# A change to a kernel

A Trainium2 kernel in Tile. Each change is traced through the code before it is run; then its result is given, and at the end why.

## The inputs

From the reference program:

~~~python
D_MODEL = 1024
BATCH = 1
SEQ = 512
DEPTH = 2
CHUNK = 64
Q_BLOCK = 128
HEAD_DIM = 128
N_MIX_HEADS = D_MODEL // HEAD_DIM
MIX_WIDTH = N_MIX_HEADS * HEAD_DIM
A_HEADS = N_MIX_HEADS // 2
B_HEADS = N_MIX_HEADS - A_HEADS
C_HEADS = N_MIX_HEADS // 2
D_HEADS = N_MIX_HEADS - C_HEADS
A_HALF = HEAD_DIM // 2
A_W = A_HEADS * HEAD_DIM
B_W = B_HEADS * HEAD_DIM
C_W = C_HEADS * HEAD_DIM
D_W = D_HEADS * HEAD_DIM
CONV_W = 4
ROPE_THETA = 10000.0
RMS_EPS = 1e-6
PLE_DIM = 256
N_GROUPS = 4
EXPERTS_PER_GROUP = 4
N_EXPERTS = N_GROUPS * EXPERTS_PER_GROUP
TOP_K_IN_GROUP = 2
EXPERT_FF = D_MODEL // 2
EVEN_SPLITS = (A_W, A_W, A_W, B_W, B_W, B_W, B_W, B_HEADS, B_HEADS)
ODD_SPLITS = (C_W, C_W, C_W, C_W, C_HEADS, C_HEADS, D_W, D_W, D_W, D_HEADS)
EVEN_IN = sum(EVEN_SPLITS)
ODD_IN = sum(ODD_SPLITS)
kernel_name = 'hybrid_chunk_causal_trunk'
_first_inputs = setup_inputs
_narrow_inputs = setup_inputs
~~~

The reference program's inputs, by name, type and shape:

~~~text
x: float32 [1, 512, 1024]
p: float32 [2, 1, 512, 256]
norm_mix: float32 [2, 1024]
norm_ffn: float32 [2, 1024]
norm_final: float32 [1024]
ab_w_in: float32 [1, 1024, 3592]
ab_w_out: float32 [1, 1024, 1024]
a_lam_q1: float32 [1, 64]
a_lam_k1: float32 [1, 64]
a_lam_q2: float32 [1, 64]
a_lam_k2: float32 [1, 64]
a_subln: float32 [1, 128]
b_conv: float32 [1, 4, 1024]
b_igate_bias: float32 [1, 4]
b_fgate_bias: float32 [1, 4]
b_norm: float32 [1, 128]
cd_w_in: float32 [1, 1024, 3596]
cd_w_out: float32 [1, 1024, 1024]
c_conv: float32 [1, 4, 1536]
c_a_log: float32 [1, 4]
c_dt_bias: float32 [1, 4]
c_norm: float32 [1, 128]
d_fgate_bias: float32 [1, 4]
moe_w_group: float32 [2, 1024, 4]
moe_b_group: float32 [2, 4]
moe_w_router: float32 [2, 1024, 16]
moe_b_router: float32 [2, 16]
moe_w_gate: float32 [2, 16, 1024, 512]
moe_w_up: float32 [2, 16, 1024, 512]
moe_w_down: float32 [2, 16, 512, 1024]
ple_w_gate: float32 [2, 1024, 1024]
ple_w_proj: float32 [2, 256, 1024]
~~~

## The kernel

This version passes the check below. Parts that the changes do not touch are left out, as marked.

~~~python
import math
from contextlib import ExitStack
import concourse.bass as bass
import concourse.tile as tile
from concourse import mybir
from concourse._compat import with_exitstack
F32 = mybir.dt.float32
F32R = mybir.dt.float32r
BF = mybir.dt.bfloat16
I32 = mybir.dt.int32
AF = mybir.ActivationFunctionType
OP = mybir.AluOpType
AX = mybir.AxisListType
S = 512
DM = 1024
T = 4
KD = 8
NH = 4
HD = 128
NE = 16
FF = 512
EPS = 1e-6
NEG = -1e30
NX = 7
C_ID, C_IOTA, C_I16, C_E128, C_ONE, C_PIDX, C_GLOB = 0, 128, 256, 272, 288, 289, 296
C_MT, C_CH, C_LT, C_SEL, C_LOAD = 296, 424, 552, 680, 392
C_MN, C_COS, C_SIN, C_EVEN = 688, 1200, 1712, 1536
C_BAND, C_MP, C_MS, C_ODD, C_END = 2224, 3120, 3248, 1152, 3376
P_SUB, P_BN, P_CN, P_CB, P_CC, P_GE, P_GO, P_GN, P_END = 0, 1, 2, 3, 35, 83, 86, 89, 105
LAST = 0
EARLY, AFTER = 4, 4
RINGS = (1, 1, 1, 1, 0, 0, 0, 2, 2, 2, 3, 2, 2, 2)
HB, XB, SB = 2, 2, 1
RAW, SPLIT, LOW, MORE = 3, 4, 4, 6
PRE = 1
MS = {mybir.EngineType.PE, mybir.EngineType.DVE, mybir.EngineType.Activation}
ALL = [mybir.EngineType.PE, mybir.EngineType.DVE, mybir.EngineType.Activation, mybir.EngineType.Pool, mybir.EngineType.SP]
SG = 3
HS = 2, 1, 1, 1
PLE = """pj 0 0;pg;pj 0 1;pj 0 2;pj 0 3;pg;pj 1 0;pj 1 1;pj 1 2;y 0;load 1;pg;pj 1 3;T 0;pg;y 1;
gate 0 0;T 1;ts 0 0;y 2;act 0 0;gate 0 1 0 6;T 2;gate 0 1 6 8;ts 0 1;y 3;load 2;tt 0 0;act 0 1;gate 0 2 0 6;T 3;gate 0 2 6 8;ts 0 2;tt 0 1;act 0 2;gate 0 3;pg;pg;pg;pg;
gate 1 0;ts 0 3;tt 0 2;act 0 3;gate 1 1;ts 1 0;tt 0 3;act 1 0;gate 1 2;ts 1 1;tt 1 0;act 1 1;gate 1 3;ts 1 2;tt 1 1;act 1 2;ts 1 3;tt 1 2;act 1 3;tt 1 3"""
DOWN = [(f, nh) for f in range(4) for nh in range(2)], [(f, nh) for nh in range(2) for f in range(4)]
XE, XK = 5, 3
RAWA = (0, 1, 2, 0, 1, 2, 0, 1)
RB = {"v": 4, "w": 8, "c0": 10, "c1": 10}
ODD_ORDER = ["C0", "C1", "V", "D0", "C2", "D1", "C3", ("C0", "C1"), "D2", ("D0", "C2"), "D3", ("D1", "C3"), ("D2", "D3")]
EVEN_OUT = [(0, 1, 2, 3), (4, 5, 6, 7)]
def _head(name):
    return int(name[1]) + (NH if name[0] == "D" else 0)
def _outs(heads):
    return [("out", nh, heads[i], heads[i + 1]) for nh in range(2) for i in range(0, len(heads), 2)]
def _layer_units(layer):
    if layer == 0:
# ... lines 55 to 60 left out
        for heads in EVEN_OUT:
            u += _outs(heads)
    else:
        u = [("gates", 1)]
        for o in ODD_ORDER:
            if o == "V":
                u += [("T", 8, k) for k in range(4)]
            elif isinstance(o, tuple):
                u += _outs([_head(n) for n in o])
            else:
                u += [("F", i, int(o[1])) for i in ((0, 1, 2, 3) if o[0] == "C" else (6, 7))]
    if len(u) % 2:
        u += [("pad",)]
    for e in range(NE + 1):
        u += [(m, e, k) if e < NE else ("pad",) for m in ("gate", "up") for k in range(4)]
        u += [("down", e - 1, k) if e else ("pad",) for k in range(4)]
    u += [("pp", 0), ("p", layer), ("pp", 1)]
    for nh in range(2):
        u += [("pg", nh, k) for k in range(4)]
    return u + [("pad",)]
UNITS = _layer_units(0) + _layer_units(1)
PADS = [0]
for c in range(len(UNITS) // 2):
    PADS.append(PADS[-1] + (UNITS[2 * c] == UNITS[2 * c + 1] == ("pad",)))
FIRST = [[i for i, u in enumerate(UNITS) if u == ("gate", 0, 0)][l] // 2 for l in range(2)]
@with_exitstack
def tile_hybrid_trunk(ctx, tc, x, wst, gains, small, lam, rwt, cst, out, stop=None):
    nc = tc.nc
    def pool_(name, bufs, **k):
        return tc.tile_pool(name=name, bufs=bufs, reuse_waits="tile", **k)
    const = ctx.enter_context(pool_("const", 1))
    st = ctx.enter_context(pool_("st", 2))
    dram = ctx.enter_context(tc.tile_pool(name="dram", bufs=1, space=bass.MemoryType.DRAM))
# ... lines 94 to 99 left out
    h = const.tile([128, T, DM], F32, name="h")
    sm = const.tile([128, P_END], F32, name="sm")
    cs = const.tile([128, C_GLOB], F32, name="cs")
    ident = cs[:, C_ID:C_ID + 128]
    iota = cs[:, C_IOTA:C_IOTA + 128]
    epsc = const.tile([128, 1], F32, name="epsc")
    nc.vector.memset(epsc, EPS)
    onesb = const.tile([128, 128], BF, name="onesb")
    nc.vector.memset(onesb, 1.0)
    identb = const.tile([128, 128], BF, name="identb")
    maskc = const.tile([128, 128], BF, name="maskc")
    maskq = const.tile([128, 128], BF, name="maskq")
    ltri = const.tile([128, 128], BF, name="ltri")
    sel = const.tile([36, NH], F32R, name="sel")
    oner = const.tile([128, 1], F32R, name="oner")
    class W:
        psum = turned = None
        banks = {}
        ring = ""
        pos = 0
        next = 0
        loaded = {}
        more = None
# ... lines 123 to 128 left out
    def transposed(cx):
        xtp = cx.enter_context(pool_("xt", 1))
        xt[:] = [xtp.tile([128, KD, S], F32R, name="xt" + i) for i in "hl"]
    def banks(cx, **n):
        W.psum = cx.enter_context(pool_("psum", 1, space=bass.MemoryType.PSUM))
        W.banks = n
        W.ring = "w"
    def pm(shape):
        return W.psum.tile(shape, F32, name="m", bufs=W.banks["m"])
    def pw(shape):
        n = W.ring if W.ring in W.banks else "w"
        return W.psum.tile(shape, F32, name=n, bufs=W.banks[n])
    def gain_bc(i, eng=None):
        g = gp.tile([128, DM], F32, name="gbc")
        (eng or nc.sync).dma_start(out=g, in_=gains[i:i + 1, :].to_broadcast([128, DM]))
        return g
    def load(src, eng=None, pool=None, c=None):
        ring = pool or rawp
        if W.rings and not pool:
            ring = W.rings[RINGS[(c - W.base - PADS[c]) % len(RINGS)]]
        r = ring.tile([128, 2, 1024], F32, name="raw")
        (eng or nc.sync).dma_start(out=r, in_=src)
        return r
    def split(src, a=None, place=None):
        hi, lo = place or [wp.tile([128, 1024], F32R, name=n) for n in ("whi", "wlo")]
        if place:
            src = src.rearrange("p (k c) -> p k c", c=hi.shape[2])
        nc.scalar.copy(hi, src)
        nc.vector.tensor_sub(lo, src, hi.bitcast(F32))
        if a:
            return (hi.rearrange("p (a b) -> p a b", a=a), lo.rearrange("p (a b) -> p a b", a=a))
        return hi, lo
    def ahead(eng=None, pool=None):
        c = W.next
        if 2 * c >= len(UNITS):
            return
        W.loaded[c] = load(wst[c], eng, pool, c)
        W.next += 1
    def load_x(t):
        nc.sync.dma_start(out=h[:, t, :], in_=x[t * 128:(t + 1) * 128, :])
# ... lines 169 to 176 left out
    nc.vector.tensor_copy(oner, cs[:, C_ONE:C_ONE + 1])
    def unit(kind, a=None, place=None):
        while UNITS[W.pos][0] == "pad":
            W.pos += 1
        assert UNITS[W.pos][0] == kind, (UNITS[W.pos], kind)
        c, half = divmod(W.pos, 2)
        if c not in W.loaded:
            W.next = c
            ahead()
        W.pos += 1
        return split(W.loaded[c][:, half, :], a, place=place)
    def mm3(ps, l, r, start, stop):
        mm(ps, l[0], r[0], start=start, stop=False)
        mm(ps, l[0], r[1], start=False, stop=False)
        mm(ps, l[1], r[0], start=False, stop=stop)
    def norm_scale(t, xn, r):
        ss = st.tile([128, 2], F32, name="nss", bufs=4)
        act(xn, h[:, t, :], AF.Square, accum_out=ss[:, 0:1])
        act(ss[:, 1:2], ss[:, 0:1], AF.Ln, bias=epsc, scale=1.0 / DM)
        act(r, ss[:, 1:2], AF.Exp, scale=-0.5)
    def norm_tile(t, gbc, xn):
        r = st.tile([128, 1], F32, name="nsr", bufs=4)
        norm_scale(t, xn, r)
        stt(xn, h[:, t, :], r, gbc, op0=OP.mult, op1=OP.mult)
        return xn
    def to_T(src, t, *halves):
        for half in halves or range(2):
            ps = pw([128, 4, 128])
            for d in range(4):
                k = 4 * half + d
                nc.tensor.transpose(ps[:, d, :], src[:, k * 128:(k + 1) * 128], ident)
            o = (slice(None), slice(4 * half, 4 * half + 4), slice(t * 128, (t + 1) * 128))
            nc.scalar.copy(xt[0][o], ps)
            last = nc.vector.tensor_sub(xt[1][o], ps, xt[0][o].bitcast(F32))
        return last
    def proj_f(w, parts=1):
        ps = pm([128, S])
        for i in range(parts):
            c = slice(i * S // parts, (i + 1) * S // parts)
            for k in range(KD):
                mm3(ps[:, c], (w[0][:, k, :], w[1][:, k, :]), (xt[0][:, k, c], xt[1][:, k, c]), k == 0, k == KD - 1)
        return ps
    def proj_t(emit):
        ps = [pm([128, 512]) for _ in range(T)]
        for i in range(4):
            w = unit("T", 2)
            for t in range(T):
                c = slice(t * 128, (t + 1) * 128)
                for j in range(2):
                    k = 2 * i + j
                    mm3(ps[t], (xt[0][:, k, c], xt[1][:, k, c]), (w[0][:, j, :], w[1][:, j, :]), k == 0, k == 7)
        for t in range(T):
            emit(t, ps[t])
    def values(v):
        def emit(t, ps):
            for n in range(NH):
                nc.scalar.copy(v[n][:, t, :HD], ps[:, n * 128:(n + 1) * 128])
        proj_t(emit)
    def conv_silu(tmp, ps, wcol, o, scale=1.0):
        acc = tmp()
        act(acc, ps, AF.Copy, scale=sm[:, wcol + 3:wcol + 4])
        for j in range(1, 4):
            stt(acc[:, j:], ps[:, :S - j], sm[:, wcol + 3 - j:wcol + 4 - j], acc[:, j:], op0=OP.mult, op1=OP.add)
        e = tmp()
        nc.gpsimd.tensor_scalar(e, acc, -80.0, None, op0=OP.max)
        act(e, e, AF.Exp, scale=-1.0)
        act(e, e, AF.Ln, bias=1.0)
        act(e, e, AF.Exp, scale=-1.0)
        stt(o, acc, scale, e, op0=OP.mult, op1=OP.mult)
    def rows_split(r, rows):
        nc.vector.memset(r.bitcast(F32), 0.0)
        nc.scalar.copy(r[0:4, :], rows)
        nc.vector.tensor_sub(r[32:36, :], rows, r[0:4, :].bitcast(F32))
    def bcast(rows, n):
        ps = pw([128, S])
        mm(ps, sel[:, n:n + 1].to_broadcast([36, 128]), rows, start=True, stop=True)
        return ps
    def log_sigmoid_rows(r4, ps, r0, bias):
        f, a = r4(), r4()
        ts(f, ps[r0:r0 + 4, :], bias, None, op0=OP.add)
        ts(a, f, -1.0, None, op0=OP.mult)
        tt(a, a, f, op=OP.max)
        act(a, a, AF.Exp, scale=-1.0)
        act(a, a, AF.Ln, bias=1.0)
        stt(f, f, 0.0, a, op0=OP.min, op1=OP.subtract)
        return f, a
    def cols_of(c, rows):
        ps = pw([128, T, NH])
        for t in range(T):
            nc.tensor.transpose(ps[:, t, :], rows[:, t * 128:(t + 1) * 128], ident[:4, :4])
        nc.vector.tensor_copy(c, ps)
    def mean_ln(tmp, src, scale):
        sq, hi, lo = tmp(), tmp(F32R), tmp(F32R)
        act(sq, src, AF.Square)
        nc.scalar.copy(hi, sq)
        tt(lo, sq, hi.bitcast(F32), op=OP.subtract)
        ps = pw([128, S])
        one = oner.to_broadcast([128, 128])
        mm(ps, one, hi, start=True, stop=False)
        mm(ps, one, lo, start=False, stop=True)
        l = tmp()
        act(l, ps, AF.Ln, bias=epsc, scale=scale)
        return l
    def out_proj(mix):
        m = len(mix)
        for nh in range(2):
            w = [unit("out", 2) for _ in range(m // 2)]
            for t in range(T):
                c = slice(t * 128, (t + 1) * 128)
                ps = pm([128, 512])
                for j in range(m):
                    x_, w_ = mix[j], w[j // 2]
                    mm3(ps, (x_[0][:, c], x_[1][:, c]), (w_[0][:, j % 2, :], w_[1][:, j % 2, :]), j == 0, j == m - 1)
                r = slice(nh * 512, (nh + 1) * 512)
                tt(h[:, t, r], h[:, t, r], ps, op=OP.add)
    def softmax_block(p, ps, n):
        nm = st.tile([128, 4], F32, name="nm", bufs=6)
        nc.vector.reduce_max(nm[:, 0:1], ps[:, :n], axis=AX.X)
        ts(nm[:, 1:2], nm[:, 0:1], -1.0, None, op0=OP.mult)
        act(p[:, :n], ps[:, :n], AF.Exp, bias=nm[:, 1:2], accum_out=nm[:, 2:3])
        nc.vector.reciprocal(nm[:, 3:4], nm[:, 2:3])
        return p, nm[:, 3:4]
    def put_T(wt, p, i):
        ps = pw([128, 4, 128])
        for j in range(i + 1):
            nc.tensor.transpose(ps[:, j, :], p[:, j * 128:(j + 1) * 128], ident)
        nc.scalar.copy(wt[:, :i + 1, i * 128:(i + 1) * 128], ps[:, :i + 1, :])
    def put_Tj(wt, p, i):
        ps = pw([128, 4, 128])
        for j in range(i + 1):
            nc.tensor.transpose(ps[:, j, :], p[:, j * 128:(j + 1) * 128], ident)
        for j in range(i + 1):
            nc.scalar.copy(wt[j][:, i * 128:(i + 1) * 128], ps[:, j, :])
    def pv(v, wt):
        o = pw([128, S])
        for j in range(T):
            w = wt[j] if isinstance(wt, list) else wt[:, j]
            mm(o[:, j * 128:], v[:, j, :HD], w[:, j * 128:], start=(j == 0), stop=(j == T - 1))
        return o
    yrow = dram.tile([(NE + NX) * 128, DM], F32, name="yrow")
    xrow = dram.tile([S, DM], F32, name="xrow")
    def norm_T(xn, g):
        for t in range(T):
            last = to_T(norm_tile(t, g, xn()), t)
        return last
    def masks(pool):
        c2 = pool.tile([128, C_LOAD], F32, name="c2", bufs=1)
        nc.sync.dma_start(out=c2, in_=cst[:, C_MT:C_MT + C_LOAD])
        nc.vector.tensor_copy(maskq, c2[:, 0:128])
        nc.vector.tensor_copy(maskc, c2[:, 128:256])
        nc.vector.tensor_copy(ltri, c2[:, 256:384])
        nc.vector.tensor_copy(sel, c2[:36, 384:384 + NH])
    def finish(pool, src, bufs=7):
        hi = pool.tile([128, S], F32R, name="mixh", bufs=bufs)
        lo = pool.tile([128, S], F32R, name="mixl", bufs=bufs)
        nc.scalar.copy(hi, src)
        nc.vector.tensor_sub(lo, src, hi.bitcast(F32))
        return hi, lo
    banks(ctx, m=4, w=4)
    def even_mixer():
        with ExitStack() as cx:
            transposed(cx)
            with pool_("np", 4) as np_:
                turned = norm_T(lambda: np_.tile([128, DM], F32, name="xn"), gain)
# ... lines 341 to 343 left out
            tmp = lambda d=F32: mp.tile([128, S], d, name="tmp", bufs=8)
            ce = mp.tile([128, C_EVEN], F32, name="ce", bufs=1)
# ... lines 346 to 349 left out
            acol = mp.tile([128, T, NH], F32, name="acol", bufs=1)
            ecol = mp.tile([128, T, NH], F32, name="ecol", bufs=1)
            mrs = mp.tile([36, S], F32R, name="mrs", bufs=1)
            lmb = st.tile([128, 4], F32, name="lmb", bufs=1)
            sgain = st.tile([128, 1], F32, name="sgain", bufs=1)
            nlam = lmb[:, 2:3]
            lm = mp.tile([128, 4, 64], F32, name="lm", bufs=1)
            nc.sync.dma_start(out=lm, in_=lam[None].to_broadcast([128, 4, 64]))
            lmt = mp.tile([128, 2, 64], F32, name="lmt", bufs=1)
# ... lines 359 to 366 left out
            va = [mp.tile([128, T, HD + 1], F32, name="v", bufs=6) for _ in range(NH)]
# ... lines 368 to 390 left out
            def rotated():
                qk = mp.tile([128, 2, S], F32, name="qk")
                for i in range(2):
                    ps = proj_f(unit("F", 8))
                    act(qk[:, i, :], ps, AF.Copy, scale=0.125 if i == 0 else 1.0)
                sw = mp.tile([128, 2, S], F32, name="sw", bufs=1)
                for q in range(4):
                    nc.gpsimd.dma_start(out=sw[q * 32:(q + 1) * 32], in_=qk[(q ^ 1) * 32:(q ^ 1) * 32 + 32])
                nc.gpsimd.tensor_tensor(sw, sw, sinb, op=OP.mult)
                tt(qk, qk, cosb, op=OP.mult)
                tt(qk, qk, sw, op=OP.add)
                return qk
            qkn = rotated()
            for n in range(NH):
# ... lines 405 to 407 left out
                wt = mp.tile([128, 4, S], F32, name="wt", bufs=1)
                def logits(i):
                    nk = 128 * (i + 1)
                    pr = []
                    for m in range(2):
                        ps = pw([128, S])
                        r = slice(64 * m, 64 * m + 64)
                        mm(ps[:, :nk], qk[r, 0, i * 128:(i + 1) * 128], qk[r, 1, :nk], start=True, stop=False)
                        mm(ps[:, nk - 128:nk], identb, maskc, start=False, stop=True)
                        pr.append(softmax_block(tmp(), ps, nk))
                    return pr
                nxt = logits(0)
                for i in range(T):
# ... lines 421 to 424 left out
                    c1 = st.tile([128, 1], F32, name="c1", bufs=4)
# ... lines 426 to 434 left out
            vb = [mp.tile([128, T, HD + 1], F32, name="v", bufs=6) for _ in range(NH)]
# ... lines 436 to 438 left out
            og = mp.tile([128, T, 512], F32, name="og", bufs=1)
# ... lines 440 to 444 left out
            def convolved(n):
                qk = mp.tile([128, 2, S], F32, name="qk")
                q, k = qk[:, 0, :], qk[:, 1, :]
                conv_silu(tmp, proj_f(unit("F", 8)), P_CB + 4 * n, q)
                conv_silu(tmp, proj_f(unit("F", 8)), P_CB + 4 * (NH + n), k, HD ** -0.5)
                return q, k
            nxt = convolved(0)
            for n in range(NH):
# ... lines 453 to 458 left out
                at = mp.tile([128, 4, S], F32, name="wt", bufs=1)
# ... lines 460 to 471 left out
                dn = st.tile([128, 2, T], F32, name="dn")
# ... lines 473 to 492 left out
                hi = xp.tile([128, S], F32R, name="mixh", bufs=7)
                lo = xp.tile([128, S], F32R, name="mixl", bufs=7)
# ... lines 495 to 499 left out
    def odd_mixer():
        with ExitStack() as cx:
            xp = cx.enter_context(pool_("xp", 2))
            mp = cx.enter_context(pool_("mp", 2))
            tmp = lambda d=F32: mp.tile([128, S], d, name=W.ring, bufs=RB[W.ring])
            co = mp.tile([128, C_ODD], F32, name="co", bufs=1)
# ... lines 506 to 512 left out
            bcol = mp.tile([128, T, NH], F32, name="bcol", bufs=1)
            betc = mp.tile([128, T, NH], F32, name="betc", bufs=1)
            ktc = mp.tile([128, T, NH], F32, name="ktc", bufs=1)
            brs = mp.tile([36, S], F32R, name="brs", bufs=1)
            crs = mp.tile([36, S], F32R, name="crs", bufs=1)
# ... lines 518 to 520 left out
            ea = st.tile([4, 1], F32, name="ea", bufs=1)
# ... lines 522 to 546 left out
            def mixer_c(o_, n):
# ... lines 548 to 559 left out
                dc = st.tile([128, 2, T], F32, name="dc")
# ... lines 561 to 636 left out
                for c in range(T):
# ... lines 638 to 643 left out
                    if c < T - 1:
                        ps = pw([128, 128])
                        mm(ps, blk(kd, c), blk(u, c), start=True, stop=True)
                        s2 = mp.tile([128, 128], F32, name="state")
# ... lines 648 to 668 left out
                def logits(i):
                    nk = 128 * (i + 1)
                    ps = pw([128, S])
                    mm(ps[:, :nk], q[:, i * 128:nk], k[:, :nk], start=True, stop=False)
                    mm(ps[:, :nk], sel[:, n:n + 1].to_broadcast([36, 128]), crs[:, :nk], start=False, stop=False)
                    mm(ps[:, nk - 128:nk], identb, maskq, start=False, stop=True)
                    return ps
# ... lines 676 to 697 left out
    def moe(cx, low, layer):
        raw = gp.tile([128, KD + 1, 20], F32, name="rw")
# ... lines 700 to 703 left out
        W.more = cx.enter_context(pool_("more", MORE, side="right"))
        kx = low.enter_context(pool_("kx", 1, side="right"))
        cw = kp_.tile([128, 2, T], F32, name="cw")
        rowi = kp_.tile([128, 2, T], I32, name="rowi")
        exi = kp_.tile([1, 8], I32, name="exi")
        exf = kp_.tile([1, 8], F32, name="exf")
        rs = kp_.tile([128, T], F32, name="rs")
        rb = kp_.tile([128, 20], F32, name="rb")
        toki = kp_.tile([128, NE], I32, name="toki")
        tokx = kp_.tile([128, NX], I32, name="tokx")
        slot = kp_.tile([128, 2, T], F32, name="slot")
        wx = kp_.tile([128, 2, 2, T, NX], BF, name="wx")
        W.rings = rawp, lowp, W.more, late
        W.base = FIRST[layer] - PADS[FIRST[layer]]
        stock = [c for c in range(FIRST[layer], FIRST[layer] + len(RINGS) + 6) if UNITS[2 * c] != ("pad",)][:len(RINGS)]
        def fetch(cs_, eng):
            for c in cs_:
                W.loaded[c] = load(wst[c], eng, c=c)
        fetch(stock[:EARLY], nc.gpsimd)
        eh = kx.tile([128, 2, KD, 128], F32R, name="eh")
        el = kx.tile([128, 2, KD, 128], F32R, name="el")
        def split_x(e, src):
            for half in range(2):
                ps = pw([128, 4, 128])
                for d in range(4):
                    k = 4 * half + d
                    nc.tensor.transpose(ps[:, d, :], src[:, k * 128:(k + 1) * 128], ident)
                o = (slice(None), e % 2, slice(4 * half, 4 * half + 4))
                W.turned = nc.scalar.copy(eh[o], ps)
                nc.vector.tensor_sub(el[o], ps, eh[o].bitcast(F32))
        def xpart(e, k):
            return eh[:, e % 2, k, :], el[:, e % 2, k, :]
        def gather(idx):
            xg = kx.tile([128, DM], F32, name="xg", bufs=XB)
            ins = nc.gpsimd.indirect_dma_start(out=xg, out_offset=None, in_=xrow,
                                               in_offset=bass.IndirectOffsetOnAxis(ap=idx, axis=0))
            return xg, ins
        def tokens(at, w, n, wh):
            tp = pw([128, n])
            tt(wh, iota[:, None, None, :].to_broadcast([128, 2, T, 128]),
               at[:, :, :, None].to_broadcast([128, 2, T, 128]), op=OP.is_equal)
            for t in range(T):
                for j in range(2):
                    for m in range(2):
                        mm(tp, wh[:, j, t, :], w[:, j, m, t, :], start=(t + j + m == 0), stop=(t == T - 1 and j + m == 2))
            return tp
        with ExitStack() as rx:
# ... lines 751 to 753 left out
            rw = rp.tile([128, KD, 40], F32R, name="rws")
            nc.vector.tensor_copy(rb, raw[:, KD, :])
            wg = rp.tile([128, KD, 20], F32, name="wg")
# ... lines 757 to 762 left out
            for i in range(2):
                pair = W.more.tile([128, 2, 1024], F32, name="raw")
# ... lines 765 to 767 left out
            rl = rp.tile([40, S], F32, name="rl")
# ... lines 769 to 787 left out
            lg = rp.tile([128, T, 20], F32, name="lg")
# ... lines 789 to 793 left out
            def first_max(v, n, name, one):
                m = rp.tile([128, n], F32, name=name + "m")
                nc.vector.reduce_max(m, v, axis=AX.X)
                b = lambda a: a[:, :, None].to_broadcast([128, n, 4])
                ii = i4.to_broadcast([128, n, 4])
                o = rp.tile([128, n, 4], F32, name=name + "o")
                tt(o, v, b(m), op=OP.is_equal)
                tt(o, o, ii, op=OP.mult)
                f = rp.tile([128, n], F32, name=name + "f")
                nc.vector.tensor_reduce(f, o, axis=AX.X, op=OP.min)
                tt(one, ii, b(f), op=OP.is_equal)
                return m
            oa = rp.tile([128, T, 5, 4], F32, name="oa")
# ... lines 807 to 809 left out
            ev = rp.tile([128, T, 4, 4], F32, name="ev")
            o2 = rp.tile([128, T, 4, 4], F32, name="o2")
# ... lines 812 to 815 left out
            ob = rp.tile([128, T, NE], BF, name="ob")
            ob4 = ob.rearrange("p t (g e) -> p t g e", g=4)
            os_ = rp.tile([128, T, 4, 4], F32, name="os")
            tt(os_, oa[:, :, 1:5, :], o2, op=OP.add)
            tt(ob4, os_, gb, op=OP.mult)
            o12 = rp.tile([128, 2, T, NE], F32, name="o12")
# ... lines 822 to 830 left out
            wb = rp.tile([128, 2, 2, T, NE], BF, name="wb")
# ... lines 832 to 836 left out
            om = rp.tile([128, 2, T, NE], F32, name="om", bufs=3)
            pos = rp.tile([128, 2, T], F32, name="pos")
            tt(om, o12, bj(pp[:, :T, :]), op=OP.mult)
            nc.vector.reduce_sum(pos, om, axis=AX.X)
            listed = nc.vector.tensor_copy(toki, tokens(pos, wb, NE, rp.tile([128, 2, T, 128], BF, name="wh")))
# ... lines 842 to 848 left out
            tot = rp.tile([128, NE], F32, name="tot")
            nc.vector.tensor_copy(tot, pp[:, T, :])
            ext = rp.tile([128, 2, NE], F32, name="ext")
# ... lines 852 to 856 left out
            xe = rp.tile([1, 8, NE], F32, name="xe")
# ... lines 858 to 863 left out
            rb = rp.tile([128, NE], F32, name="rb")
            tt(rb, ext[:, 1, :], ext[:, 0, :], op=OP.subtract)
            ts(rb, rb, 128.0, -128.0, op0=OP.mult, op1=OP.add)
            sums = rp.tile([128, 2, 2, T], F32, name="sums")
            for i, a in enumerate((e128, rb)):
                om = rp.tile([128, 2, T, NE], F32, name="om", bufs=3)
                tt(om, o12, a[:, None, None, :].to_broadcast([128, 2, T, NE]), op=OP.mult)
                nc.vector.reduce_sum(sums[:, i], om, axis=AX.X)
            over = rp.tile([128, 2, T], F32, name="over")
            xloc = rp.tile([128, 2, T], F32, name="xloc")
            rowf = rp.tile([128, 2, T], F32, name="rowf")
# ... lines 875 to 882 left out
            eqx = rp.tile([128, 2, T, NX], F32, name="eqx")
# ... lines 884 to 886 left out
            ge = rp.tile([128, 2, T, NX], F32, name="ge")
# ... lines 888 to 896 left out
            pt = rp.tile([128, T, 4], F32, name="pt")
            m12 = rp.tile([128, 2, T], F32, name="m12")
# ... lines 899 to 903 left out
            ptop = rp.tile([128, T], F32, name="ptop")
            nc.vector.reduce_sum(ptop, pt, axis=AX.X)
            nc.vector.reciprocal(ptop, ptop)
            ee = rp.tile([128, T], F32, name="ee")
            tt(ee, m12[:, 1], m12[:, 0], op=OP.subtract)
            act(ee, ee, AF.Exp)
            er = rp.tile([128, T], F32, name="er")
# ... lines 911 to 914 left out
        with pool_("wk", 2) as wk:
            def rows_of(e, dtype=F32):
                return gp.tile([128, DM], dtype, name="gbc") if e % 2 else wk.tile([128, DM], dtype, name="y", bufs=1)
            def product(g, u, s=None):
                if s is None:
                    s = wk.tile([128, FF], F32, name="sg", bufs=SB)
                act(s, g, AF.Tanh, scale=0.5)
                stt(s, s, 1.0, g, op0=OP.add, op1=OP.mult)
                tt(s, s, u, op=OP.mult)
                return s
            def swiglu(g, u):
                return turned_s(product(g, u))
            def turned_s(s):
                ps = pw([128, 4, 128])
                for f in range(4):
                    nc.tensor.transpose(ps[:, f, :], s[:, f * 128:(f + 1) * 128], ident)
                return ps
            def split_h(ps, place=None):
                hh, hl = place or [wk.tile([128, 4, 128], F32R, name=n, bufs=HB) for n in ("hh", "hl")]
                act(hh, ps, AF.Copy, scale=0.5)
                stt(hl, ps, 0.5, hh.bitcast(F32), op0=OP.mult, op1=OP.subtract)
                return hh, hl
            def swiglu_into(gu, place):
                split_h(swiglu(*gu), place)
            def expert_of(b):
                return nc.sync.value_load(exi[0:1, b:b + 1], min_val=0, max_val=NE - 1)
            def tokens_of(b, parity):
                xgx = rows_of(parity)
                nc.gpsimd.indirect_dma_start(out=xgx, out_offset=None, in_=xrow,
                                             in_offset=bass.IndirectOffsetOnAxis(ap=tokx[:, b:b + 1], axis=0))
                return xgx
            def put_rows(b, y, yp):
                nc.scalar.copy(y[:, 0:512], yp[0])
                nc.vector.tensor_copy(y[:, 512:1024], yp[1])
                nc.gpsimd.dma_start(out=yrow[(NE + b) * 128:(NE + b + 1) * 128, :], in_=y)
            def rare(at, b):
                ex = expert_of(b)
                xgx = tokens_of(b, at + 1)
                def part(c, i, a=None):
                    n = RAWA[2 * c + i] if a else i
                    u = wp.tile([128, 1024], F32, name=("wlo", "whi")[n]) if n < 2 else rows_of(at + 1)
                    src = wst[bass.ds(ex * 6 + (FIRST[layer] + c), 1), :, i, :].rearrange("o p b -> (o p) b")
                    nc.sync.dma_start(out=u, in_=src)
                    return split(u, a)
                split_x(at, xgx)
                gu = []
                for m in range(2):
                    ps = pw([128, FF])
                    for kp in range(4):
                        w = part(2 * m + kp // 2, kp % 2, 2)
                        for j in range(2):
                            k = 2 * kp + j
                            mm3(ps, xpart(at, k), (w[0][:, j, :], w[1][:, j, :]), k == 0, k == 7)
                    gu.append(ps)
                s = product(*gu, rows_of(at + 1)[:, :FF])
                hx = rows_of(at + 1, F32R).rearrange("p (h f c) -> p h f c", h=2, f=4)
                hh, hl = split_h(turned_s(s), (hx[:, 0], hx[:, 1]))
                yp = [pw([128, 512]) for _ in range(2)]
                for f in range(4):
                    w = part(10 + f // 2, f % 2)
                    for nh in range(2):
                        r = slice(nh * 512, (nh + 1) * 512)
                        mm3(yp[nh], (hh[:, f, :], hl[:, f, :]), (w[0][:, r], w[1][:, r]), f == 0, f == 3)
                put_rows(b, rows_of(at + 1), yp)
                if b + 1 < NX:
                    with tc.If(nx > b + 1, preferred_fallthrough_block=True):
                        rare(at, b + 1)
            def down(yp, h_, w, f):
                for nh in range(2):
                    r = slice(nh * 512, (nh + 1) * 512)
                    mm3(yp[nh], (h_[0][:, f, :], h_[1][:, f, :]), (w[0][:, r], w[1][:, r]), f == 0, f == 3)
            def with_block(at, gu, place, last, yp):
                w = unit("down")
                ex = expert_of(0)
                chunks = []
                for c in (0, 1, 2, 3, 10, 11):
                    r = W.more.tile([128, 2, 1024], F32, name="raw")
                    src = wst[bass.ds(ex * 6 + (FIRST[layer] + c), 1)].rearrange("o p u b -> (o p) u b")
                    nc.sync.dma_start(out=r, in_=src)
                    chunks += [r[:, 0, :], r[:, 1, :]]
                split_x(at, tokens_of(0, at))
                swiglu_into(gu, place)
                down(yp, last, w, 0)
                bu = []
                for m in range(2):
                    ps = pw([128, FF])
                    for kp in range(4):
                        w = split(chunks.pop(0), 2)
                        for j in range(2):
                            k = 2 * kp + j
                            mm3(ps, xpart(at, k), (w[0][:, j, :], w[1][:, j, :]), k == 0, k == 7)
                    bu.append(ps)
                with tc.high_priority(offset=40):
                    s = product(*bu)
                down(yp, last, unit("down"), 1)
                with tc.If(nx > 1, preferred_fallthrough_block=True, label="rare%d" % layer):
                    rare(at, 1)
                hx = rows_of(at, F32R).rearrange("p (h f c) -> p h f c", h=2, f=4)
                bh = hx[:, 0], hx[:, 1]
                with tc.high_priority(offset=40):
                    split_h(turned_s(s), bh)
                down(yp, last, unit("down"), 2)
                bp = [pw([128, 512]) for _ in range(2)]
                for f in range(4):
                    down(bp, bh, split(chunks.pop(0)), f)
                put_rows(0, rows_of(at + 1), bp)
                down(yp, last, unit("down"), 3)
            def without_block(at, gu, place, last, yp):
                with tc.high_priority(offset=40):
                    swiglu_into(gu, place)
                for f in range(4):
                    down(yp, last, unit("down"), f)
            nx = nc.values_load(exi[0:1, NX:NX + 1], min_val=0, max_val=NX,
                                skip_runtime_bounds_check_because="1024 places fill at most 7 further blocks")
            hs = None
            for e in range(NE + 1):
                if e == XE - 1:
                    tc.mark_branch_hint_location("more%d" % layer, hint=nx > 0, engines=ALL)
                if e < NE:
                    if e + 2 < NE:
                        xg.append(gather(toki[:, e + 2:e + 3])[0])
                    gu = []
                    for m in ("gate", "up"):
                        ps = pm([128, FF])
                        for kp in range(4):
                            w = pre.pop(0) if pre else unit(m, 2)
                            for j in range(2):
                                k = 2 * kp + j
                                mm3(ps, xpart(e, k), (w[0][:, j, :], w[1][:, j, :]), k == 0, k == 7)
                        gu.append(ps)
                        if m == "gate" and e + 1 < NE:
                            split_x(e + 1, xg[e + 1])
                    if e == 0:
                        wh = wk.tile([128, FF], F32, name="sg", bufs=SB).bitcast(BF)
                        wh = wh.rearrange("p (a t b) -> p a t b", a=2, t=T)
                        nc.vector.tensor_copy(tokx, tokens(slot, wx, NX, wh))
                    if e == XE:
                        hh, hl = [wk.tile([128, 4, 128], F32R, name=n, bufs=HB) for n in ("hh", "hl")]
                    else:
                        with tc.high_priority(offset=40):
                            hh, hl = split_h(swiglu(*gu))
                last, hs = hs, (hh, hl)
                if e == XE:
                    yp = [pm([128, 512]) for _ in range(2)]
                    for _ in range(XK):
                        ahead()
                    at = W.pos
                    with tc.If(nx > 0, preferred_fallthrough_block=True, label="more%d" % layer) as some:
                        tc.mark_branch_hint_location("rare%d" % layer, hint=nx > 1, engines=ALL)
                        with_block(e, gu, hs, last, yp)
                    W.pos = at
                    with some.Else():
                        without_block(e, gu, hs, last, yp)
                elif e:
                    yp = [pm([128, 512]) for _ in range(2)]
                    w = {}
                    for f, nh in DOWN[e == NE]:
                        if f not in w:
                            w[f] = unit("down")
                        r = slice(nh * 512, (nh + 1) * 512)
                        mm3(yp[nh], (last[0][:, f, :], last[1][:, f, :]), (w[f][0][:, r], w[f][1][:, r]), f == 0, f == 3)
                if e:
                    y = rows_of(e - 1)
                    for nh in range(2):
                        r = slice(nh * 512, (nh + 1) * 512)
                        nc.scalar.copy(y[:, r], yp[nh])
                        if e == NE:
                            put = nc.scalar.dma_start(out=yrow[(e - 1) * 128:e * 128, r], in_=y[:, r])
                    if e < NE:
                        put = nc.scalar.dma_start(out=yrow[(e - 1) * 128:e * 128, :], in_=y)
        W.rings = None
        return cw, rowi, put
    def ple(cx, layer, cw, rowi, put):
        mp = cx.enter_context(pool_("pl", 1))
        PLACE = lambda i: W.more if i < 2 else rawp
        tc.keep_in_program_order(nc.scalar.preload_act_table_set("natural_log_exp_and_others"))
        for i in range(2):
            ahead(pool=PLACE(i))
        pj = [W.more.tile([128, 2, 1024], F32, name="raw") for _ in range(2)]
        with tc.issue_after(put.ins):
            for i in range(PRE):
                ahead(nc.scalar, PLACE(2 + i))
        order = ExitStack()
        order.enter_context(tc.manual_schedule(engines=MS))
        w = [unit("pp", 2)]
        pe_ = unit("p", None, [x_[:, :, 3 * 128:] for x_ in xt])
        with tc.issue_after(put.ins):
            w.append(unit("pp", 2))
        pg, gated = [], {}
        def project(nh, t):
            ps = pm([128, 512])
            for j in range(2):
                mm3(ps, (pe_[0][:, 4 * j + t, :], pe_[1][:, 4 * j + t, :]), (w[nh][0][:, j, :], w[nh][1][:, j, :]), j == 0, j == 1)
            nc.scalar.copy(pj[t // 2][:, t % 2, nh * 512:(nh + 1) * 512], ps)
        def rows(t):
            for j in range(2):
                yg = mp.tile([128, DM], F32, name="yg", bufs=5)
                W.got = nc.gpsimd.indirect_dma_start(
                    out=yg, out_offset=None, in_=yrow,
                    in_offset=bass.IndirectOffsetOnAxis(ap=rowi[:, j, t:t + 1], axis=0))
                for i in range(HS[t]):
                    c = slice(i * DM // HS[t], (i + 1) * DM // HS[t])
                    stt(h[:, t, c], yg[:, c], cw[:, j, t:t + 1], h[:, t, c], op0=OP.mult, op1=OP.add)
        def loads(n):
            with tc.issue_after(W.got.ins):
                for _ in range(n):
                    ahead(nc.gpsimd, rawp)
        def gate(nh, t, k0=0, k1=KD):
            if k0 == 0:
                gated[nh, t] = pm([128, 512])
            ps = gated[nh, t]
            c = slice(t * 128, (t + 1) * 128)
            for k in range(k0, k1):
                wk = pg[4 * nh + k // 2]
                mm3(ps, (xt[0][:, k, c], xt[1][:, k, c]), (wk[0][:, k % 2, :], wk[1][:, k % 2, :]), k == 0, k == 7)
        def clip(nh, t):
            ps, s = gated[nh, t], mp.tile([128, 512], F32, name="sg", bufs=SG)
            ts(s, ps, -80.0, None, op0=OP.max)
            gated[nh, t] = s
        def sigm(nh, t):
            s = gated[nh, t]
            act(s, s, AF.Exp, scale=-1.0)
            act(s, s, AF.Ln, bias=1.0)
            act(s, s, AF.Exp, scale=-1.0)
        def put_h(nh, t):
            s, r = gated.pop((nh, t)), slice(nh * 512, (nh + 1) * 512)
            tt(s, s, pj[t // 2][:, t % 2, r], op=OP.mult)
            tt(h[:, t, r], h[:, t, r], s, op=OP.add)
# ... lines 1143 to 1163 left out
        last = W.got
# ... lines 1165 to 1167 left out
        xn = lambda: mp.tile([128, DM], F32, name="yg", bufs=5)
# ... lines 1169 to 1173 left out
    def finish_h():
        for t in range(T):
            nc.sync.dma_start(out=out[t * 128:(t + 1) * 128, :], in_=h[:, t, :])
    def layer(i, cx):
        with ExitStack() as wx:
            with ExitStack() as low:
                r = moe(wx, low, i)
            transposed(cx)
            ple(wx, i, *r)
# ... lines 1183 to 1229 left out
    for layer in range(2):
# ... lines 1231 to 1286 left out
_NAMES = ["x", "wst", "gains", "small", "lam", "rwt", "cst"]
def kernel(**inputs):
# ... lines 1289 to 1296 left out
    for name in _NAMES:
        a = _np.ascontiguousarray(packed[name])
        arrays[f"in_{name}_dram"] = a
        args.append(nc.dram_tensor(f"in_{name}_dram", a.shape, _mybir.dt.from_np(a.dtype), kind="ExternalInput").ap())
    args.append(nc.dram_tensor("out_0_dram", (S, DM), F32, kind="ExternalOutput").ap())
# ... lines 1302 to 1306 left out
~~~

## The check

Each version is built for the chip and then run in the instruction-level simulator with its race detector on. The run must end, and the outputs must be finite and agree with the reference within bounds. A version can fail by a data race, a semaphore race, a deadlock, NaN or inf, wrong values, a read of memory that it has not written, or a refusal by the build. The simulator fills memory that was never written with NaN and refuses most reads of bytes that still belong to an earlier tile. Tile gives a tile its slot at its first write; tiles of one tag take their slots in the order in which the code first writes them, while other ready work may be reordered; a deadlock over slots is found when the kernel is built.

## Change 1, to the kernel above

~~~diff
--- before.py
+++ after.py
@@ -983,8 +983,13 @@
                 for nh in range(2):
                     r = slice(nh * 512, (nh + 1) * 512)
                     mm3(yp[nh], (h_[0][:, f, :], h_[1][:, f, :]), (w[0][:, r], w[1][:, r]), f == 0, f == 3)
-            def with_block(at, gu, place, last, yp):
-                w = unit("down")
+            def put_y(e, yp):
+                y = rows_of(e)
+                for nh in range(2):
+                    r = slice(nh * 512, (nh + 1) * 512)
+                    nc.scalar.copy(y[:, r], yp[nh])
+                nc.scalar.dma_start(out=yrow[e * 128:(e + 1) * 128, :], in_=y)
+            def with_block(at, xgx, gu, place, last, yp):
                 ex = expert_of(0)
                 chunks = []
                 for c in (0, 1, 2, 3, 10, 11):
@@ -992,96 +997,101 @@
                     src = wst[bass.ds(ex * 6 + (FIRST[layer] + c), 1)].rearrange("o p u b -> (o p) u b")
                     nc.sync.dma_start(out=r, in_=src)
                     chunks += [r[:, 0, :], r[:, 1, :]]
-                split_x(at, tokens_of(0, at))
-                swiglu_into(gu, place)
-                down(yp, last, w, 0)
-                bu = []
-                for m in range(2):
-                    ps = pw([128, FF])
+                def half():
+                    ps = pm([128, FF])
                     for kp in range(4):
                         w = split(chunks.pop(0), 2)
                         for j in range(2):
                             k = 2 * kp + j
                             mm3(ps, xpart(at, k), (w[0][:, j, :], w[1][:, j, :]), k == 0, k == 7)
-                    bu.append(ps)
+                    return ps
                 with tc.high_priority(offset=40):
-                    s = product(*bu)
-                down(yp, last, unit("down"), 1)
+                    swiglu_into(gu, place)
+                split_x(at, xgx)
+                down(yp, last, unit("down"), 0)
+                bu = [half()]
                 with tc.If(nx > 1, preferred_fallthrough_block=True, label="rare%d" % layer):
                     rare(at, 1)
+                    split_x(at, xgx)
+                bu.append(half())
                 hx = rows_of(at, F32R).rearrange("p (h f c) -> p h f c", h=2, f=4)
                 bh = hx[:, 0], hx[:, 1]
                 with tc.high_priority(offset=40):
-                    split_h(turned_s(s), bh)
-                down(yp, last, unit("down"), 2)
+                    swiglu_into(bu, bh)
+                for f in range(1, 4):
+                    down(yp, last, unit("down"), f)
+                put_y(at - 1, yp)
                 bp = [pw([128, 512]) for _ in range(2)]
                 for f in range(4):
                     down(bp, bh, split(chunks.pop(0)), f)
-                put_rows(0, rows_of(at + 1), bp)
-                down(yp, last, unit("down"), 3)
+                put_rows(0, rows_of(at), bp)
             def without_block(at, gu, place, last, yp):
                 with tc.high_priority(offset=40):
                     swiglu_into(gu, place)
                 for f in range(4):
                     down(yp, last, unit("down"), f)
+                put_y(at - 1, yp)
             nx = nc.values_load(exi[0:1, NX:NX + 1], min_val=0, max_val=NX,
                                 skip_runtime_bounds_check_because="1024 places fill at most 7 further blocks")
             hs = None
-            for e in range(NE + 1):
-                if e == XE - 1:
-                    tc.mark_branch_hint_location("more%d" % layer, hint=nx > 0, engines=ALL)
-                if e < NE:
-                    if e + 2 < NE:
-                        xg.append(gather(toki[:, e + 2:e + 3])[0])
-                    gu = []
-                    for m in ("gate", "up"):
-                        ps = pm([128, FF])
-                        for kp in range(4):
-                            w = pre.pop(0) if pre else unit(m, 2)
-                            for j in range(2):
-                                k = 2 * kp + j
-                                mm3(ps, xpart(e, k), (w[0][:, j, :], w[1][:, j, :]), k == 0, k == 7)
-                        gu.append(ps)
-                        if m == "gate" and e + 1 < NE:
-                            split_x(e + 1, xg[e + 1])
-                    if e == 0:
-                        wh = wk.tile([128, FF], F32, name="sg", bufs=SB).bitcast(BF)
-                        wh = wh.rearrange("p (a t b) -> p a t b", a=2, t=T)
-                        nc.vector.tensor_copy(tokx, tokens(slot, wx, NX, wh))
+            with tc.manual_schedule(engines={mybir.EngineType.SP}):
+                for e in range(NE + 1):
+                    if e == XE - 1:
+                        tc.mark_branch_hint_location("more%d" % layer, hint=nx > 0, engines=ALL)
+                    if e < NE:
+                        if e == XE:
+                            xgx = tokens_of(0, e)
+                        if e + 2 < NE:
+                            xg.append(gather(toki[:, e + 2:e + 3])[0])
+                        gu = []
+                        for m in ("gate", "up"):
+                            ps = pm([128, FF])
+                            for kp in range(4):
+                                w = pre.pop(0) if pre else unit(m, 2)
+                                for j in range(2):
+                                    k = 2 * kp + j
+                                    mm3(ps, xpart(e, k), (w[0][:, j, :], w[1][:, j, :]), k == 0, k == 7)
+                            gu.append(ps)
+                            if m == "gate" and e + 1 < NE:
+                                split_x(e + 1, xg[e + 1])
+                        if e == 0:
+                            wh = wk.tile([128, FF], F32, name="sg", bufs=SB).bitcast(BF)
+                            wh = wh.rearrange("p (a t b) -> p a t b", a=2, t=T)
+                            nc.vector.tensor_copy(tokx, tokens(slot, wx, NX, wh))
+                        if e == XE:
+                            hh, hl = [wk.tile([128, 4, 128], F32R, name=n, bufs=HB) for n in ("hh", "hl")]
+                        else:
+                            with tc.high_priority(offset=40):
+                                hh, hl = split_h(swiglu(*gu))
+                    last, hs = hs, (hh, hl)
                     if e == XE:
-                        hh, hl = [wk.tile([128, 4, 128], F32R, name=n, bufs=HB) for n in ("hh", "hl")]
-                    else:
-                        with tc.high_priority(offset=40):
-                            hh, hl = split_h(swiglu(*gu))
-                last, hs = hs, (hh, hl)
-                if e == XE:
-                    yp = [pm([128, 512]) for _ in range(2)]
-                    for _ in range(XK):
-                        ahead()
-                    at = W.pos
-                    with tc.If(nx > 0, preferred_fallthrough_block=True, label="more%d" % layer) as some:
-                        tc.mark_branch_hint_location("rare%d" % layer, hint=nx > 1, engines=ALL)
-                        with_block(e, gu, hs, last, yp)
-                    W.pos = at
-                    with some.Else():
-                        without_block(e, gu, hs, last, yp)
-                elif e:
-                    yp = [pm([128, 512]) for _ in range(2)]
-                    w = {}
-                    for f, nh in DOWN[e == NE]:
-                        if f not in w:
-                            w[f] = unit("down")
-                        r = slice(nh * 512, (nh + 1) * 512)
-                        mm3(yp[nh], (last[0][:, f, :], last[1][:, f, :]), (w[f][0][:, r], w[f][1][:, r]), f == 0, f == 3)
-                if e:
-                    y = rows_of(e - 1)
-                    for nh in range(2):
-                        r = slice(nh * 512, (nh + 1) * 512)
-                        nc.scalar.copy(y[:, r], yp[nh])
-                        if e == NE:
-                            put = nc.scalar.dma_start(out=yrow[(e - 1) * 128:e * 128, r], in_=y[:, r])
-                    if e < NE:
-                        put = nc.scalar.dma_start(out=yrow[(e - 1) * 128:e * 128, :], in_=y)
+                        yp = [pm([128, 512]) for _ in range(2)]
+                        for _ in range(XK):
+                            ahead()
+                        at = W.pos
+                        with tc.If(nx > 0, preferred_fallthrough_block=True, label="more%d" % layer) as some:
+                            tc.mark_branch_hint_location("rare%d" % layer, hint=nx > 1, engines=ALL)
+                            with_block(e, xgx, gu, hs, last, yp)
+                        W.pos = at
+                        with some.Else():
+                            without_block(e, gu, hs, last, yp)
+                    elif e:
+                        yp = [pm([128, 512]) for _ in range(2)]
+                        w = {}
+                        for f, nh in DOWN[e == NE]:
+                            if f not in w:
+                                w[f] = unit("down")
+                            r = slice(nh * 512, (nh + 1) * 512)
+                            mm3(yp[nh], (last[0][:, f, :], last[1][:, f, :]), (w[f][0][:, r], w[f][1][:, r]), f == 0, f == 3)
+                    if e and e != XE:
+                        y = rows_of(e - 1)
+                        for nh in range(2):
+                            r = slice(nh * 512, (nh + 1) * 512)
+                            nc.scalar.copy(y[:, r], yp[nh])
+                            if e == NE:
+                                put = nc.scalar.dma_start(out=yrow[(e - 1) * 128:e * 128, r], in_=y[:, r])
+                        if e < NE:
+                            nc.scalar.dma_start(out=yrow[(e - 1) * 128:e * 128, :], in_=y)
         W.rings = None
         return cw, rowi, put
     def ple(cx, layer, cw, rowi, put):
~~~

### Trace

1. Hunks in order.
- `put_y` is new: it copies `yp` to a `rows_of(e)` tile and stores that tile to `yrow`.
- `with_block` takes `xgx`; `half()` accumulates into `pm` (tag "m") instead of `pw`; `rare` now stands between the two halves, followed by a second `split_x(at, xgx)`.
- The four `down` calls are regrouped, `put_y(at - 1, yp)` enters both branches, and `put_rows` uses `rows_of(at)`.
- The expert loop is placed under `manual_schedule` for SP.
- At e = XE = 5, `xgx = tokens_of(0, e)` runs before the branch.
- The common row store is skipped at e = 5, and `put` is set only at e = NE.

2. `put_y`. With at = 5, `rows_of(4)` is even, so it is tag "y", bufs=1, and the store goes to rows 512 to 639 of `yrow`. The removed line used `rows_of(e - 1)` at e = 5, the same tag and rows. Both branches store, so expert 4's rows are written on either path. The copies are ScalarE reads of PSUM into SBUF, which is legal.

3. `xgx`. `tokens_of(0, 5)` takes `rows_of(5)`, tag "gbc". Is `tokx` written by then? It is, at e = 0, by `nc.vector.tensor_copy(tokx, tokens(slot, wx, NX, wh))`. With nx = 0 the gather still runs. `tokens` sums one-hot products over all 128 output rows, so an unfilled place has a written sum; without a match that sum is 0, a valid row of the 512-row `xrow`. The store at e = 4 (`rows_of(3)`, also "gbc") is earlier in the code.

4. Could `rare` destroy `xgx` before the second `split_x`? Inside `rare(5, 1)` every row tile is `rows_of(at + 1)` = `rows_of(6)`, tag "y". Deeper calls keep `at`. So "gbc" is not touched by `rare`.

5. Could `rare` spoil the second half's operand? `split_x(at, xgx)` in `rare` overwrites `eh[:, 1]` and `el[:, 1]` with block 1. The added `split_x(at, xgx)` inside the same If restores block 0 before `bu.append(half())`. With nx = 1 nothing overwrote it. Expert 6 sits in index 0, from `split_x(6, xg[6])`. Values hold on both paths.

6. Weight order. `chunks` has 12 halves: gate takes 4, up takes 4, down takes 4. The closure pops them in that order with `rare` between, and `rare` pops none. The down units are taken as f = 0, then `range(1, 4)`: four in all, so `W.pos` ends alike in both branches.

7. SP in program order: can a load wait for something SP issues later? At e = 5 the gate and up units are compact indices 28 to 31 (e = 0 has 4, later experts have 6). `RINGS` positions 0 to 3 place them in ring 1. Then `for _ in range(XK)` loads 32, 33, 34 at positions 4 to 6, ring 0, `rawp`; the previous holders there are 18 to 20, read at e = 3. The six block loads use `W.more`, MORE = 6, whose previous holders are positions 7, 8, 9, 11, 12, 13, that is 21 to 27, read by the end of e = 4. No cycle comes from SP.

8. `put`. `ple` uses `put.ins`; it is assigned at e = NE on both halves, so the last assignment is unchanged.

9. "gbc" in the branch: `hx = rows_of(at, F32R)` follows `xgx`, and `put_rows(0, rows_of(at), bp)` follows `hx`. The copies of `bp` come after the last matmul that reads `bh`. The `gp` pool's bufs line is left out, so whether `hx` must take `xgx`'s slot is not decided here.

10. PSUM tag "m". `banks(ctx, m=4, w=4)` gives four slots, eight banks in all, so no spare bank exists. At e = 5, `gu` holds two, written by the gate and up matmuls before the branch. `yp` is made by `pm` before the branch, and its first write is `down(yp, last, unit("down"), 0)` inside it, taking the other two. That is 4 of 4. Next comes `bu = [half()]` with `ps = pm([128, FF])`: a fifth tile of "m". Whose slot can it take?

11. Candidate one: `yp`. Its first group is open until f = 3, and `down` for 1 to 3 stands after both halves; `put_y` reads it later still. Those matmuls would have to run early. The read of `yp` then has to happen too, and `without_block` also writes and reads the same `yp` tiles.

12. Candidate two: `gu`. In this branch its last reader is `swiglu_into(gu, place)`, which precedes `half()`. Seen inside this branch alone, both slots come free in time: gate half takes one, up half the other. But `gu` is also passed to `without_block(e, gu, hs, last, yp)`, whose `swiglu_into(gu, place)` reads it in the Else.

13. What frees a tile? One release is made per tile, and it depends on all accessors; an If body is scheduled as a unit that does not interleave with what is outside. `gu`'s accessors include the Else's reads, which lie outside the If body. So its release can come only after the body that is asking for its slot. `half()` is inside that body and cannot finish without the slot. The same holds for `yp`.

14. Does the old code meet this? There `bu` and `bp` came from `pw`, whose earlier holders (`split_x(e + 1, ...)` at e = 5) have no reader in either branch, and inside the branch "m" had no fifth tile. So the old text never asked the If body to reuse a tile shared with the Else. The change introduces that demand. A builder that released a tile separately in each branch would let it through, which limits certainty.

15. Remaining: `pw` use. `bu` no longer occupies "w" across `rare`; `rare` needs two gate/up tiles, transposes and two outputs in turn, which four slots serve. `bp` is allocated after the `bh` transposes. No conflict appears.

16. Weighing. Values, token operand, weight order and SP order close. The standing fault is the fifth "m" tile in the If while `gu` and `yp` hold all four slots and are still due to be accessed by the Else. The forecast is that slot allocation cannot proceed and the build reports a deadlock; a pass would need release of `gu` on each branch alone.

Verdict before the run: it deadlocks (chance of passing: 42 in 100).

### Result

The version deadlocked.

~~~text
DeadlockException: Deadlock detected!
Tile m_3748 (needed by I-3753, InstMatmult from kernel.py::189) is waiting for a slot of tag 'm' (without tag= or offset=, a tile's tag is its name) of pool 'psum' (bufs=4); all of that tag's slots are held by m_3562, m_3621, m_3668, m_3669.
If the tiles on a line above must be live at the same time, raise bufs= for their tag or give some of them another tag.
  line 1312, in kernel: with _tile.TileContext(nc) as tc:
~~~

## Trying a fix

Steps 10 to 13 found it. The waiting m_3748 is the gate half's `ps` from `half()`; m_3562 and m_3621 are `gu`, m_3668 and m_3669 `yp`, filling bufs=4. `half()` needs `pw`. `xgx`, also made outside, may likewise keep its "gbc" slot, so later row tiles take "y".

~~~diff
--- before.py
+++ after.py
@@ -999,5 +999,5 @@
                     chunks += [r[:, 0, :], r[:, 1, :]]
                 def half():
-                    ps = pm([128, FF])
+                    ps = pw([128, FF])
                     for kp in range(4):
                         w = split(chunks.pop(0), 2)
@@ -1015,5 +1015,5 @@
                     split_x(at, xgx)
                 bu.append(half())
-                hx = rows_of(at, F32R).rearrange("p (h f c) -> p h f c", h=2, f=4)
+                hx = rows_of(at + 1, F32R).rearrange("p (h f c) -> p h f c", h=2, f=4)
                 bh = hx[:, 0], hx[:, 1]
                 with tc.high_priority(offset=40):
@@ -1021,9 +1021,9 @@
                 for f in range(1, 4):
                     down(yp, last, unit("down"), f)
-                put_y(at - 1, yp)
                 bp = [pw([128, 512]) for _ in range(2)]
                 for f in range(4):
                     down(bp, bh, split(chunks.pop(0)), f)
-                put_rows(0, rows_of(at), bp)
+                put_y(at - 1, yp)
+                put_rows(0, rows_of(at + 1), bp)
             def without_block(at, gu, place, last, yp):
                 with tc.high_priority(offset=40):
~~~

The body then asks for no "m" slot beyond `gu` and `yp`. The gate half now takes one of four "w" slots. In "y", bufs=1, `hx` ends with the `bp` matmuls, then `put_y` and `put_rows` follow in turn. The remaining risk is another tile from outside whose slot the body asks for, or a hidden ordering fault under the SP schedule. Chance of passing: 77 in 100.

The patched version passed the check.

The pass confirms that taking both halves from `pw` cures the slot deadlock; the patched version was not run on a chip. It does not show that "gbc" would have blocked: that part rests on the left-out `gp` line, and no run tests it alone. Given up is the place of `put_y` before the `bp` matmuls, and the "y" slot (bufs=1) now serves `hx`, `put_y` and `put_rows` in turn.

## Why change 1 failed

The deciding rule is Tile's, as step 13 states it: a release depends on all accessors of the tile, the Else's included, and an If body is scheduled as one unit. For a tile that the Else also reads or writes, a last use inside the body therefore does not free its slot for that body.

Before the change these lines were protected because `bu` came from `pw`: inside the branch, tag "m" was asked for nothing beyond `gu` and `yp`.

On a chip. The build stops while the instructions are being ordered, so no program exists and nothing reaches a chip.

The trace in hindsight. The forecast was right. Steps 10 to 13 decided it: four slots counted, the fifth found in `half()`, and `gu` and `yp` shown still due in the Else. The result goes against the release on each branch that step 14 left open.

Two slips, beside the cause. Step 7's "that is 21 to 27" names seven indices; ring 2's six positions give 21, 22, 23, 25, 26 and 27, since 24 is in ring 3. Step 15's "no longer" misstates the earlier kernel, where `s = product(*bu)`, the last reader of `bu`, already stands before `rare`. Step 9's doubt about `hx` and `xgx` sharing "gbc" stays open, since the patched version takes `hx` from `rows_of(at + 1)`, tag "y".

To carry over. When a tile allocation inside an If body is added or moves to another tag, count that tag's slots including tiles made before the If that the Else also reads or writes: their last use in the If body does not free them for that body.
